# A change to a kernel

A Trainium2 kernel in Tile for eight cores. Each change is traced through the code before it is run; then its result is given, and at the end why.

## The inputs

From the reference program:

~~~python
D_MODEL = 1024
BATCH = 1
SEQ = 1024
DEPTH = 1
CHUNK = 64
Q_BLOCK = 128
EPS = 1e-6
MLSTM_HEADS = 4
MLSTM_HD = D_MODEL // MLSTM_HEADS
MLSTM_W = MLSTM_HEADS * MLSTM_HD
CONV_K = 4
DIFF_HEADS = 8
DIFF_HD = D_MODEL // (2 * DIFF_HEADS)
DIFF_W = DIFF_HEADS * 2 * DIFF_HD
RET_HEADS = 4
RET_HD = D_MODEL // RET_HEADS
RET_W = RET_HEADS * RET_HD
FFN_HIDDEN = -(-8 * D_MODEL // (3 * 256)) * 256
IN_SIZES = (MLSTM_W, MLSTM_W, MLSTM_W, MLSTM_W, MLSTM_HEADS, MLSTM_HEADS,
            DIFF_W, DIFF_W, DIFF_W,
            RET_W, RET_W, RET_W, RET_W,
            3 * D_MODEL)
N_IN = sum(IN_SIZES)
kernel_name = "hybrid_mlstm_diffattn_retention_block"
_drawn_inputs = setup_float32
def setup_float32(seed: int = 0) -> dict:
    key = jax.random.key(0)
    ks = jax.random.split(key, 16)
    f32 = jnp.float32
    def nrm(kk, shape, scale):
        return jax.random.normal(kk, shape, f32) * scale
    x = nrm(ks[0], (BATCH, SEQ, D_MODEL), 1.0)
    norm_gains = 1.0 + nrm(ks[1], (DEPTH, 4, D_MODEL), 0.05)
    w_in = nrm(ks[2], (DEPTH, D_MODEL, N_IN), D_MODEL ** -0.5)
    mlstm_conv = nrm(ks[3], (DEPTH, CONV_K, 2 * MLSTM_W), CONV_K ** -0.5)
    f_bias = jnp.broadcast_to(jnp.linspace(3.0, 6.0, MLSTM_HEADS, dtype=f32), (DEPTH, MLSTM_HEADS))
    i_bias = jnp.zeros((DEPTH, MLSTM_HEADS), f32)
    mlstm_gate_bias = jnp.stack([i_bias, f_bias], axis=1) + nrm(ks[4], (DEPTH, 2, MLSTM_HEADS), 0.1)
    diff_lambda = nrm(ks[5], (DEPTH, 4, DIFF_HD), 0.1)
    diff_subln = 1.0 + nrm(ks[6], (DEPTH, 2 * DIFF_HD), 0.05)
    w_mlstm_out = nrm(ks[7], (DEPTH, MLSTM_W, D_MODEL), MLSTM_W ** -0.5)
    w_diff_out = nrm(ks[8], (DEPTH, DIFF_W, D_MODEL), DIFF_W ** -0.5)
    w_ret_out = nrm(ks[9], (DEPTH, RET_W, D_MODEL), RET_W ** -0.5)
    w_out = nrm(ks[10], (DEPTH, D_MODEL, D_MODEL), D_MODEL ** -0.5)
    w_ffn_in = nrm(ks[11], (DEPTH, D_MODEL, 2 * FFN_HIDDEN), D_MODEL ** -0.5)
    w_ffn_out = nrm(ks[12], (DEPTH, FFN_HIDDEN, D_MODEL), FFN_HIDDEN ** -0.5)
    return {"x": x, "norm_gains": norm_gains, "w_in": w_in, "mlstm_conv": mlstm_conv,
            "mlstm_gate_bias": mlstm_gate_bias, "diff_lambda": diff_lambda,
            "diff_subln": diff_subln, "w_mlstm_out": w_mlstm_out, "w_diff_out": w_diff_out,
            "w_ret_out": w_ret_out, "w_out": w_out, "w_ffn_in": w_ffn_in,
            "w_ffn_out": w_ffn_out}
def setup_float32(seed=0):
    import zlib
    import numpy as np
    out = dict(_drawn_inputs(seed))
    spreads = {}
    factors = {}
    for name, (base, spread) in spreads.items():
        noise = np.random.default_rng([zlib.crc32(name.encode()), seed]).standard_normal(out[name].shape)
        drawn = base * np.exp(spread * noise) if base else spread * noise
        out[name] = __import__('jax').numpy.asarray(drawn.astype(out[name].dtype))
    for name, factor in factors.items():
        out[name] = (out[name] * factor).astype(out[name].dtype)
    return out
def setup_inputs():
    return {k: jnp.asarray(v).astype(jnp.bfloat16) for k, v in setup_float32(0).items()}
~~~

## The kernel

This version passes the check below.

~~~python
from contextlib import ExitStack
import ml_dtypes
import numpy as np
import concourse.bass as bass
from concourse import mybir
from concourse.kernels.custom_comms.mesh import tile_mesh_alltoall_device
from concourse.libnrt import PhysicalAddress
from concourse.replica_groups import get_dma_mask_from_physical, logical_to_physical_core_id
F32 = mybir.dt.float32
BF16 = mybir.dt.bfloat16
ALU = mybir.AluOpType
ACT = mybir.ActivationFunctionType
AX = mybir.AxisListType
D = 1024
S = 1024
P = 128
KB = D // P
NT = S // P
HID = 2816
EPS = 1e-6
GROUPS = [list(range(8))]
LAM_INIT = 0.2
NSC = 16
RT = 2.0 ** -6 / (256.0 * EPS) ** 0.5
def input_shard_spec():
    return {}
def _tables():
    sc = np.zeros((8, P, NSC), np.float32)
    for c in range(8):
        m = c < 4
        sc[c, :, 0] = 1.0 if m else 0.0
        sc[c, :, 1] = 0.0 if m else 1.0
        sc[c, :, 2] = 0.0 if m else 20.0
        sc[c, :, 3] = 0.0 if m else 8.0 * RT
        sc[c, :, 4] = 8.0 * RT if m else 0.0
        gam = 1.0 - 2.0 ** (-5.0 - (c - 4))
        sc[c, :, 5] = 0.0 if m else np.log(gam / (1.0 - gam))
        sc[c, :, 6] = 0.5 if m else 0.0
        sc[c, :, 7] = 0.0 if m else 0.5
        sc[c, :, 8] = -np.log(16.0)
        sc[c, :, 9] = 2.0 ** -6 if m else 0.0
        sc[c, :, 10] = np.log(2.0 ** -12)
    pos = np.arange(S)
    ka = np.zeros((8, 64, S), np.float32)
    qa = np.zeros((8, 64, S), np.float32)
    bd = np.zeros((8, 2, P, P), np.float32)
    q = np.arange(P)[:, None]
    k = np.arange(P)[None, :]
    for c in range(8):
        s = 2.0 ** -(c + 1)
        ka[c, 0] = s * (pos // P) * P
        ka[c, 1] = s * (pos % P)
        ka[c, 2] = 1.0
        ka[c, 3] = 1.0
        ka[c, 32] = 1.0
        qa[c, 0] = 1.0
        qa[c, 1] = 1.0
        qa[c, 2] = -s * (pos // P) * P
        qa[c, 3] = -s * (pos % P)
        cor = np.where(k > q, -2.0 * s * (k - q), 0.0)
        cor = np.where((k // 64) <= (q // 64), cor, -1e30)
        bd[c, 0] = cor
        bd[c, 1] = cor.T
    bf = ml_dtypes.bfloat16
    return sc, ka.astype(bf), qa.astype(bf), bd.astype(bf), np.eye(P).astype(bf)
def kernel(tc, ins, outs):
    nc = tc.nc
    with ExitStack() as es:
        _emit(tc, nc, ins, outs[0], es)
def _emit(tc, nc, ins, out, es):
    sc_np, ka_np, qa_np, bd_np, id_np = _tables()
    sc_d = nc.inline_tensor(sc_np)
    ka_d = nc.inline_tensor(ka_np)
    qa_d = nc.inline_tensor(qa_np)
    bd_d = nc.inline_tensor(bd_np)
    id_d = nc.inline_tensor(id_np)
    x = ins["x"][0]
    gains = ins["norm_gains"][0]
    w_in = ins["w_in"][0]
    conv = ins["mlstm_conv"][0]
    gbias = ins["mlstm_gate_bias"][0]
    dlam = ins["diff_lambda"][0]
    subln = ins["diff_subln"]
    w_outs = [ins["w_mlstm_out"][0], ins["w_diff_out"][0], ins["w_ret_out"][0]]
    w_out = ins["w_out"][0]
    w_f1 = ins["w_ffn_in"][0]
    w_f2 = ins["w_ffn_out"][0]
    pid = nc.partition_id()
    half = pid // 4
    head = pid % 4
    const = es.enter_context(tc.sbuf_pool(name="const", bufs=1))
    mem = es.enter_context(tc.sbuf_pool(name="mem", bufs=1))
    work = es.enter_context(tc.sbuf_pool(name="work", bufs=2))
    psum = es.enter_context(tc.psum_pool(name="psum", bufs=1))
    def at(kb, shape, dt, name):
        return mem.tile(shape, dt, name=name, offset=int(kb * 1024))
    turn = {"a": 0, "b": 0, "c": 0}
    def bank(kind, first, count, banks):
        n = turn[kind]
        turn[kind] += 1
        return psum.tile([P, 512 * banks], F32, name=f"ps{kind}{n}", offset=2048 * (first + n % count * banks))
    def big():
        return bank("a", 0, 2, 2)
    def single():
        return bank("c", 0, 4, 1)
    def small():
        return bank("b", 4, 4, 1)
    eng = mybir.EngineType
    es.enter_context(tc.manual_schedule(engines={eng.PE, eng.SP}))
    def cols(dst, c0, n):
        nc.sync.dma_start(out=dst, in_=w_in[:, bass.ds(c0, n)].rearrange("(k p) n -> p k n", p=P))
    xts = []
    def load_x(t):
        xt = at(131 + 2 * t, [P, D], BF16, f"x{t}")
        nc.sync.dma_start(out=xt[:], in_=x[t * P:(t + 1) * P, :])
        xts.append(xt)
    for t in range(4):
        load_x(t)
    ident = const.tile([P, P], BF16, name="ident")
    nc.scalar.dma_start(out=ident[:], in_=id_d[:, :])
    gr = const.tile([32, P], BF16, name="gr")
    nc.scalar.dma_start(out=gr[:], in_=gains.rearrange("g (k p) -> (g k) p", p=P))
    wdk = at(88.75, [P, KB, 2, P], BF16, "wdk")
    cols(wdk[:, :, 1, :], pid * 128 + 5128, 128)
    cols(wdk[:, :, 0, :], pid * 128 + 4104, 128)
    for t in range(4, NT):
        load_x(t)
    wqk = at(24, [P, KB, 2, 256], BF16, "wqk")
    lbase = pid * 256 + half * 6152
    cols(wqk[:, :, 1, :], lbase + 1024, 256)
    sc = const.tile([P, NSC], F32, name="sc")
    nc.sync.dma_start(out=sc[:], in_=sc_d[bass.ds(pid, 1), :, :].rearrange("o p n -> p (o n)"))
    cvr = const.tile([8, 256], BF16, name="cvr")
    nc.sync.dma_start(out=cvr[0:4, :], in_=conv[:, bass.ds(head * 256, 256)])
    nc.sync.dma_start(out=cvr[4:8, :], in_=conv[:, bass.ds(head * 256 + 1024, 256)])
    kaug = [at(92.75 + 2 * c, [P, S], BF16, f"kaug{c}") for c in range(2)]
    qaug = [at(96.75 + 2 * c, [P, S], BF16, f"qaug{c}") for c in range(2)]
    for c in range(2):
        lo = 64 if c == 0 else 0
        nc.sync.dma_start(out=kaug[c][lo:lo + 64, :], in_=ka_d[bass.ds(pid, 1), :, :].rearrange("o r s -> (o r) s"))
        nc.sync.dma_start(out=qaug[c][lo:lo + 64, :], in_=qa_d[bass.ds(pid, 1), :, :].rearrange("o r s -> (o r) s"))
    bd = const.tile([P, 2, P], BF16, name="bd")
    nc.sync.dma_start(out=bd[:], in_=bd_d[bass.ds(pid, 1), :, :, :].rearrange("o c p n -> p (o c) n"))
    cols(wqk[:, :, 0, :], lbase, 256)
    wvg = at(80.5, [P, KB, 516], BF16, "wvg")
    for i in range(3):
        cols(wvg[:, :, i * P:(i + 1) * P], pid * 128 + 11272 + 1024 * i, 128)
    cols(wvg[:, :, 384:512], pid * 128 + 6152, 128)
    wg = const.tile([P, KB, 8], BF16, name="wg")
    nc.sync.dma_start(out=wg[:], in_=w_in[:, 4096:4104].rearrange("(k p) n -> p k n", p=P))
    gbt = const.tile([P, 8], BF16, name="gbt")
    nc.sync.dma_start(out=gbt[:], in_=gbias.rearrange("a o -> (a o)").partition_broadcast(P))
    wvo = at(32, [P, KB, 2, 256], BF16, "wvo")
    cols(wvo[:, :, 0, :], lbase + 2048, 256)
    cols(wvo[:, :, 1, :], lbase + 3072, 256)
    lamt = const.tile([P, 4, 64], BF16, name="lamt")
    nc.sync.dma_start(out=lamt[:], in_=dlam.rearrange("a b -> (a b)").partition_broadcast(P))
    sub = const.tile([P, 1], BF16, name="sub")
    nc.sync.dma_start(out=sub[:], in_=subln.rearrange("o e -> e o"))
    slots = [0, 8, 16, 163, 24, 56, 64, 80.5, 32, 40, 48, 72, 155, 131, 139, 147]
    ring = []
    for b in (0, 2, 1):
        ring += [(w_outs[b], n * 512, 512) for n in range(2)]
    ring += [(w_out, n * 512, 512) for n in range(2)]
    for c0 in range(0, HID, 512):
        ring += [(w_f1, c0, min(512, HID - c0)), (w_f1, HID + c0, min(512, HID - c0))]
    nk2 = HID // P
    for k0 in range(0, nk2, 4):
        ring.append((None, k0, min(4, nk2 - k0)))
    wr = []
    def issue(upto):
        while len(wr) < min(upto, len(ring)):
            n = len(wr)
            w, c0, wd = ring[n]
            t = at(slots[n % len(slots)], [P, KB * 512], BF16, f"wr{n}")
            if w is None:
                v = t[:].rearrange("p (k n) -> p k n", n=1024)
                nc.sync.dma_start(out=v[:, 0:wd, :], in_=w_f2[c0 * P:(c0 + wd) * P, :].rearrange("(k p) n -> p k n", p=P))
            else:
                v = t[:].rearrange("p (k n) -> p k n", n=512)
                nc.sync.dma_start(out=v[:, :, 0:wd], in_=w[:, c0:c0 + wd].rearrange("(k p) n -> p k n", p=P))
            wr.append(v)
    used = [0]
    def done(n):
        used[0] += n
        if used[0] > 2:
            issue(len(slots) + used[0])
    issue(4)
    g1b = const.tile([P, D], BF16, name="g1b")
    nc.sync.dma_start(out=g1b[:], in_=gains[1, :].partition_broadcast(P))
    g3b = const.tile([P, D], BF16, name="g3b")
    nc.sync.dma_start(out=g3b[:], in_=gains[3, :].partition_broadcast(P))
    xo = const.tile([P, D], BF16, name="xo")
    nc.sync.dma_start(out=xo[:], in_=x[bass.ds(pid * P, P), :])
    mhalf = const.tile([P, 8], F32, name="mhalf")
    ones = const.tile([P, P], F32, name="ones")
    tri = const.tile([P, P], F32, name="tri")
    idf = const.tile([P, P], F32, name="idf")
    vd = at(100.75, [P, NT, 132], BF16, "vd")
    nm = at(102.875, [P, NT, P], BF16, "nm")
    gT = const.tile([P, 32], F32, name="gT")
    hT = at(40, [P, KB, S], BF16, "hT")
    ss = const.tile([P, NT], F32, name="ss")
    def rsqrt(dst, src, scale, eps_):
        n = src.shape[-1]
        nc.vector.tensor_scalar(dst, src, scale, eps_, ALU.mult, ALU.add)
        nc.gpsimd.tensor_tensor(dst, dst, mhalf[:, 0:n], ALU.pow)
    def sq(t, on_act):
        jk = at(56 + 2 * t, [P, D], BF16, f"junk{t}")
        if on_act:
            nc.scalar.activation(jk[:], xts[t][:], ACT.Square, accum_out=ss[:, t:t + 1])
        else:
            nc.vector.tensor_tensor_reduce(
                out=jk[:], in0=xts[t][:], in1=xts[t][:], scale=1.0, scalar=0.0,
                op0=ALU.mult, op1=ALU.add, accum_out=ss[:, t:t + 1])
    def scale_x(t, e):
        e.tensor_scalar(xts[t][:], xts[t][:], ss[:, t:t + 1], None, ALU.mult)
    def tr_x(g):
        for k in range(KB):
            ps = small()
            psb = ps[:].bitcast(BF16)
            for j in range(4):
                nc.tensor.transpose(psb[:, j * P:(j + 1) * P], xts[g * 4 + j][:, k * P:(k + 1) * P], ident[:])
            dst = hT[:, k, g * 512:(g + 1) * 512]
            if k % 2 == 1:
                nc.scalar.mul(dst, psb[:, 0:512], gT[:, k:k + 1])
            else:
                nc.vector.tensor_scalar(dst, psb[:, 0:512], gT[:, k:k + 1], None, ALU.mult)
    def proj_half(ps, w, n):
        for k in range(KB):
            nc.tensor.matmul(ps, w(k), hT[:, k, n * 512:(n + 1) * 512], start=(k == 0), stop=(k == KB - 1))
    def diff_qk(n, which):
        sl_ = slice(n * 512, (n + 1) * 512)
        ps = small()
        proj_half(ps[:], lambda k: wdk[:, k, which, :], n)
        if which == 1:
            nc.scalar.copy(kaug[0][0:64, sl_], ps[0:64, :])
            nc.vector.tensor_copy(kaug[1][64:128, sl_], ps[64:128, :])
        else:
            nc.scalar.mul(qaug[0][0:64, sl_], ps[0:64, :], 0.125)
            nc.vector.tensor_scalar(qaug[1][64:128, sl_], ps[64:128, :], 0.125, None, ALU.mult)
    def warm(n, w, r):
        ps = small()
        for _ in range(n):
            nc.tensor.matmul(ps[:, 0:512], w, r, start=True, stop=True)
    with tc.manual_schedule(engines={eng.Activation, eng.DVE, eng.Pool}):
        nc.gpsimd.memset(mhalf[:], -0.5)
        nc.gpsimd.memset(nm[:], 0.0)
        nc.gpsimd.memset(ones[:], 1.0)
        nc.gpsimd.memset(vd[:, :, 128:132], 1.0)
        nc.gpsimd.affine_select(out=tri[:], in_=ones[:], pattern=[[1, P]], compare_op=ALU.is_ge,
                                fill=0.0, base=0, channel_multiplier=-1)
        nc.gpsimd.tensor_copy(idf[:], ident[:])
        gps = small()
        gpsb = gps[:].bitcast(BF16)
        warm(5, nm[:, 0, :], nm[:, 0:4, :].rearrange("p a b -> p (a b)"))
        nc.tensor.transpose(gpsb[:, 0:32], gr[:], ident[0:32, 0:32])
        warm(14, nm[:, 0, :], nm[:, 0:4, :].rearrange("p a b -> p (a b)"))
        sq(0, True)
        sq(1, False)
        sq(2, True)
        sq(3, False)
        rsqrt(ss[:, 0:4], ss[:, 0:4], 1.0 / D, EPS)
        for t in range(4):
            scale_x(t, nc.vector)
        nc.vector.tensor_copy(gT[:], gpsb[:, 0:32])
        tr_x(0)
        sq(4, True)
        sq(5, False)
        diff_qk(0, 1)
        sq(6, True)
        sq(7, False)
        diff_qk(0, 0)
        rsqrt(ss[:, 4:8], ss[:, 4:8], 1.0 / D, EPS)
        scale_x(4, nc.vector)
        scale_x(5, nc.vector)
        scale_x(6, nc.vector)
        nc.scalar.mul(xts[7][:], xts[7][:], ss[:, 7:8])
    gi = const.tile([P, NT, 2], F32, name="gi")
    bias = const.tile([P, 2], F32, name="bias")
    lf = const.tile([P, NT], F32, name="lf")
    lt = const.tile([P, NT], F32, name="lt")
    pre = const.tile([P, NT + 1], F32, name="pre")
    Fc = const.tile([P, NT], F32, name="Fc")
    uc = const.tile([P, NT], F32, name="uc")
    ub = const.tile([P, NT], F32, name="ub")
    mc = const.tile([P, NT], F32, name="mc")
    enm = const.tile([P, NT], F32, name="enm")
    c8 = const.tile([NT, P], F32, name="c8")
    pm = const.tile([P, NT + 1], F32, name="pm")
    tl = const.tile([P, NT], F32, name="tl")
    Mb = at(121, [P, S], F32, "Mb")
    one = ones[:, 0:1]
    nc.gpsimd.tensor_copy(wvg[:, :, 512:513], wg[:, :, bass.ds(head, 1)])
    nc.gpsimd.tensor_copy(wvg[:, :, 513:514], wg[:, :, bass.ds(head + 4, 1)])
    for i in range(2):
        nc.gpsimd.tensor_copy(bias[:, i:i + 1], gbt[:, bass.ds(head + 4 * i, 1)])
    nc.gpsimd.tensor_scalar(bias[:], bias[:], sc[:, 0:1], None, ALU.mult)
    nc.gpsimd.tensor_add(bias[:, 1:2], bias[:, 1:2], sc[:, 5:6])
    nc.gpsimd.memset(pre[:, 0:1], 0.0)
    nc.gpsimd.memset(pm[:, 0:1], 0.0)
    rows = {}
    def row_a():
        nc.vector.tensor_scalar(lf[:], gi[:, :, 1], sc[:, 0:1], bias[:, 1:2], ALU.mult, ALU.add)
        nc.scalar.activation(lt[:], lf[:], ACT.Abs)
        nc.scalar.activation(lt[:], lt[:], ACT.Exp, scale=-1.0)
        nc.scalar.activation(lt[:], lt[:], ACT.Ln, bias=1.0)
        nc.vector.scalar_tensor_tensor(out=lf[:], in0=lf[:], scalar=0.0, in1=lt[:], op0=ALU.min, op1=ALU.subtract)
        nc.vector.tensor_tensor_scan(out=pre[:, 1:NT + 1], data0=one.to_broadcast([P, NT]), data1=lf[:], initial=0.0,
                                     op0=ALU.mult, op1=ALU.add)
        nc.vector.tensor_scalar(uc[:], gi[:, :, 0], sc[:, 0:1], bias[:, 0:1], ALU.mult, ALU.add)
    def row_b():
        ps = small()
        nc.tensor.matmul(ps[:, 0:NT], tri[:], lf[:], start=True, stop=False)
        nc.tensor.matmul(ps[:, 0:NT], ones[:], pre[:, 0:NT], start=False, stop=True)
        nc.vector.tensor_sub(uc[:], uc[:], ps[:, 0:NT])
        nc.vector.tensor_copy(Fc[:], ps[:, 0:NT])
    def row_c():
        ps = small()
        nc.tensor.matmul(ps[0:NT, 0:P], uc[:], idf[:], start=True, stop=True)
        nc.vector.tensor_tensor_scan(out=c8[:], data0=one[0:NT].to_broadcast([NT, P]), data1=ps[0:NT, 0:P], initial=0.0,
                                     op0=ALU.mult, op1=ALU.max)
        nc.vector.tensor_scalar(ub[:], uc[:], -float(np.log(16.0)), None, ALU.add)
    c3 = const.tile([72, P], BF16, name="c3")
    id3 = const.tile([72, NT], BF16, name="id3")
    cr = const.tile([NT, P], F32, name="cr")
    nc.gpsimd.memset(c3[:], 0.0)
    nc.gpsimd.tensor_add(id3[:], ident[0:72, 0:8], ident[0:72, 32:40])
    nc.gpsimd.tensor_add(id3[:], id3[:], ident[0:72, 64:72])
    def row_split():
        nc.vector.tensor_copy(c3[0:8, :], c8[:])
        nc.vector.tensor_sub(cr[:], c8[:], c3[0:8, :])
        nc.vector.tensor_copy(c3[32:40, :], cr[:])
        nc.vector.tensor_copy(c3b[:], cr[:])
        nc.vector.tensor_sub(cr[:], cr[:], c3b[:])
        nc.vector.tensor_copy(c3[64:72, :], cr[:])
    c3b = const.tile([NT, P], BF16, name="c3b")
    def row_d():
        mb = [small(), small()]
        for j in range(NT):
            nc.tensor.matmul(mb[j // 4][:, j % 4 * P:(j % 4 + 1) * P], id3[:, j:j + 1].to_broadcast([72, P]), c3[:], start=True, stop=True)
        ps = small()
        nc.tensor.matmul(ps[:, 0:NT], c8[:], idf[0:NT, 0:NT], start=True, stop=True)
        mv = [m[:].rearrange("p (j n) -> p j n", n=P) for m in mb]
        for n in range(2):
            nc.vector.tensor_copy(tl[:, n * 4:n * 4 + 4], mv[n][:, :, P - 1])
        nc.vector.tensor_tensor_scan(out=pm[:, 1:NT + 1], data0=tl[:], data1=tl[:], initial=0.0, op0=ALU.max, op1=ALU.max)
        for n in range(2):
            nc.vector.tensor_tensor(Mb[:, n * 512:(n + 1) * 512].rearrange("p (j n) -> p j n", n=P), mv[n],
                                    pm[:, n * 4:n * 4 + 4].unsqueeze(2).to_broadcast([P, 4, P]), ALU.max)
        nc.vector.tensor_tensor(mc[:], ps[:, 0:NT], pm[:, 0:NT], ALU.max)
        nc.vector.tensor_add(mc[:], mc[:], Fc[:])
        nc.scalar.activation(enm[:], mc[:], ACT.Exp, scale=-2.0, bias=sc[:, 10:11])
    taps = const.tile([P, 2, 2, 4], F32, name="taps")
    cps = small()
    cpsb = cps[:].bitcast(BF16)
    for h in range(2):
        nc.tensor.transpose(cpsb[:, h * 8:(h + 1) * 8], cvr[:, h * P:(h + 1) * P], ident[0:8, 0:8])
    nc.vector.tensor_scalar(taps[:].rearrange("p a b c -> p (a b c)"), cpsb[:, 0:16], sc[:, 6:7], None, ALU.mult)
    nc.vector.tensor_scalar(taps[:, :, :, 3], taps[:, :, :, 3], sc[:, 7:8], None, ALU.add)
    lp = const.tile([P, 2, 64], F32, name="lp")
    nc.gpsimd.tensor_mul(lp[:], lamt[:, 0:4:2, :], lamt[:, 1:4:2, :])
    ls = const.tile([P, 2], F32, name="ls")
    nc.vector.reduce_sum(ls[:], lp[:], AX.X)
    nc.scalar.activation(ls[:], ls[:], ACT.Exp)
    nlam = const.tile([P, 1], F32, name="nlam")
    nc.vector.tensor_scalar(nlam[:], ls[:, 1:2], ls[:, 0:1], -LAM_INIT, ALU.subtract, ALU.add)
    sub8 = const.tile([P, 1], F32, name="sub8")
    nc.vector.tensor_scalar(sub8[:], sub[:], 1.0 - LAM_INIT, None, ALU.mult)
    lin = {}
    def lin_qk(b, h, ns=(0, 1)):
        if 0 in ns:
            raw = at(72 + 2.25 * h, [P, S + 4], BF16, f"raw{b}{h}")
            nc.gpsimd.memset(raw[:, 0:4], 0.0)
            lin[b, h] = raw, at(56 + 4 * h, [P, S], F32, f"acc{b}{h}")
        raw, acc = lin[b, h]
        for n in ns:
            ps = small()
            proj_half(ps[:], lambda k: wqk[:, k, b, h * P:(h + 1) * P], n)
            nc.scalar.copy(raw[:, 4 + n * 512:516 + n * 512], ps[:])
            nc.scalar.mul(acc[:, n * 512:(n + 1) * 512], ps[:], taps[:, h, b, 3:4])
        if 1 not in ns:
            return
        for j in range(3):
            nc.vector.scalar_tensor_tensor(out=acc[:], in0=raw[:, j + 1:j + 1 + S], scalar=taps[:, h, b, j:j + 1],
                                           in1=acc[:], op0=ALU.mult, op1=ALU.add)
        lin[b, h] = acc
    def lin_act(b, h):
        acc = lin[b, h]
        th = at(64 + 4 * h, [P, S], F32, f"th{b}{h}")
        nc.scalar.activation(th[:], acc[:], ACT.Tanh, scale=sc[:, 0:1], bias=sc[:, 2:3])
        dst = at(104.875 + 4 * b + 2 * h, [P, S], BF16, f"lin{b}{h}")
        nc.vector.scalar_tensor_tensor(out=dst[:], in0=th[:], scalar=1.0, in1=acc[:], op0=ALU.add, op1=ALU.mult)
        lin[b, h] = dst
    tgs = at(156, [P, NT, 384], BF16, "tgs")
    def vd_gates(t):
        pg, pv = small(), small()
        for k in range(KB):
            h = hT[:, k, t * P:(t + 1) * P]
            nc.tensor.matmul(pg[:, 0:384], h, wvg[:, k, 0:384], start=(k == 0), stop=(k == KB - 1))
            nc.tensor.matmul(pv[:, 0:130], h, wvg[:, k, 384:514], start=(k == 0), stop=(k == KB - 1))
        nc.vector.tensor_copy(vd[:, t, 0:P], pv[:, 0:128])
        nc.vector.tensor_copy(gi[:, t, :], pv[:, 128:130])
        nc.scalar.activation(tgs[:, t, :], pg[:, 0:384], ACT.Tanh, scale=0.5)
    vl = at(112.875, [P, NT, 260], BF16, "vl")
    nc.vector.tensor_copy(vl[:, :, 256:257], sc[:, 9:10].to_broadcast([P, NT, 1]))
    og = at(117, [P, NT, 256], BF16, "og")
    vops = {}
    def lin_vo_half(t, g):
        if g == 0:
            vops[t] = small()
        ps = vops[t]
        for k in range(g * 4, g * 4 + 4):
            nc.tensor.matmul(ps[:], hT[:, k, t * P:(t + 1) * P], wvo[:, k, :, :].rearrange("p a b -> p (a b)"),
                             start=(k == 0), stop=(k == KB - 1))
        if g == 0:
            return
        nc.scalar.copy(vl[:, t, 0:256], ps[:, 0:256])
        tz = at(76.5 + t % 2, [P, 256], F32, f"tz{t}")
        nc.scalar.activation(tz[:], ps[:, 256:512], ACT.Tanh, scale=0.5)
        zz = at(78.5 + t % 2, [P, 256], F32, f"zz{t}")
        nc.vector.tensor_scalar(zz[:], ps[:, 256:512], sc[:, 3:4], sc[:, 4:5], ALU.mult, ALU.add)
        nc.vector.scalar_tensor_tensor(out=og[:, t, :], in0=tz[:], scalar=1.0, in1=zz[:], op0=ALU.add, op1=ALU.mult)
    mrow = [96, 32]
    def row_max(i, c):
        ps = big()
        w = (i + 1) * P
        for n in range(0, w, 512):
            e = min(n + 512, w)
            last = e == w
            nc.tensor.matmul(ps[:, n:e], qaug[c][:, i * P:(i + 1) * P], kaug[c][:, n:e], start=True, stop=not last)
            if last:
                nc.tensor.matmul(ps[:, i * P:w], ident[:], bd[:, 0, :], start=False, stop=True)
        nc.vector.tensor_reduce(nm[:, i, mrow[c]:mrow[c] + 1], ps[:, 0:w], AX.X, ALU.max, negate=True)
    def max_rows(g):
        ps = small()
        for j in range(4):
            nc.tensor.matmul(ps[:, j * P:(j + 1) * P], nm[:, g * 4 + j, :], ident[:], start=True, stop=True)
        nc.vector.tensor_copy(qaug[0][96:97, g * 512:(g + 1) * 512], ps[96:97, :])
        nc.scalar.copy(qaug[1][32:33, g * 512:(g + 1) * 512], ps[32:33, :])
    def chunks(j):
        a = j * P
        r = []
        while a < S:
            e = min(S, (a // 512 + 1) * 512)
            r.append((a, e))
            a = e
        return r
    poff = [0.25 * sum(NT - i for i in range(j)) for j in range(NT)]
    pd = [[None] * NT, [None] * NT]
    pl = [None] * NT
    late = [False]
    def score_bank(j):
        if j < 4:
            return big(), 0
        return (single() if late[0] else small()), 512
    def diff_scores(j, c):
        ps, o = score_bank(j)
        for a, e in chunks(j):
            first = a == j * P
            nc.tensor.matmul(ps[:, a - o:e - o], kaug[c][:, j * P:(j + 1) * P], qaug[c][:, a:e], start=True, stop=not first)
            if first:
                nc.tensor.matmul(ps[:, a - o:a - o + P], ident[:], bd[:, 1, :], start=False, stop=True)
        pd[c][j] = at(131 + 9 * c + poff[j], [P, S - j * P], BF16, f"pd{c}_{j}")
        nc.scalar.activation(pd[c][j][:], ps[:, j * P - o:S - o], ACT.Exp)
    def lin_scores(j):
        ps, o = score_bank(j)
        for a, e in chunks(j):
            for h in range(2):
                nc.tensor.matmul(ps[:, a - o:e - o], lin[1, h][:, j * P:(j + 1) * P], lin[0, h][:, a:e], start=(h == 0), stop=(h == 1))
        wt = at(158 + 2 * (j % 2), [P, S], BF16, f"wt{j}")
        dg = work.tile([P, P], F32, name="dg")
        nc.vector.tensor_scalar(dg[:], Mb[:, j * P:(j + 1) * P], uc[:, j:j + 1], 0.0, ALU.subtract, ALU.max)
        nc.scalar.activation(dg[:], dg[:], ACT.Exp, scale=-1.0, bias=sc[:, 8:9])
        nc.gpsimd.affine_select(out=wt[:, j * P:(j + 1) * P], in_=dg[:], pattern=[[1, P]], compare_op=ALU.is_ge,
                                fill=0.0, base=0, channel_multiplier=-1)
        if j < NT - 1:
            nc.scalar.activation(wt[:, (j + 1) * P:S], Mb[:, (j + 1) * P:S], ACT.Exp, scale=-1.0, bias=ub[:, j:j + 1])
        pl[j] = at(149 + poff[j], [P, S - j * P], BF16, f"pl{j}")
        nc.vector.tensor_mul(pl[j][:], ps[:, j * P - o:S - o], wt[:, j * P:S])
    sd = at(125, [P, NT, P], BF16, "sd")
    oa = at(88.75, [P, NT, P], F32, "oa")
    so_d = const.tile([P, NT], F32, name="so_d")
    dparts = {}
    def diff_values(i):
        ps = single()
        for c in range(2):
            for j in range(i + 1):
                nc.tensor.matmul(ps[:, c * 256:c * 256 + 129], pd[c][j][:, (i - j) * P:(i - j + 1) * P], vd[:, j, 0:129],
                                 start=(j == 0), stop=(j == i))
        rr = work.tile([P, 2], F32, name=f"rr{i % 2}")
        nc.vector.reciprocal(rr[:], ps[:, 0:512].rearrange("p (c n) -> p c n", c=2)[:, :, 128])
        o1 = work.tile([P, P], F32, name=f"o1{i % 2}")
        nc.vector.tensor_scalar(rr[:, 1:2], rr[:, 1:2], nlam[:], None, ALU.mult)
        nc.scalar.mul(o1[:], ps[:, 256:384], rr[:, 1:2])
        dparts[i] = (ps, rr, o1)
    def diff_fin(i):
        ps, rr, o1 = dparts[i]
        nc.vector.scalar_tensor_tensor(out=oa[:, i, :], in0=ps[:, 0:128], scalar=rr[:, 0:1], in1=o1[:], op0=ALU.mult, op1=ALU.add)
        jk = work.tile([P, P], BF16, name="jk2")
        nc.scalar.activation(jk[:], oa[:, i, :], ACT.Square, accum_out=so_d[:, i:i + 1])
    hds = [None] * 4
    def diff_norm(g):
        s2 = slice(g * 2, g * 2 + 2)
        rsqrt(so_d[:, s2], so_d[:, s2], 1.0 / P, EPS)
    def diff_scale(g):
        hd = work.tile([P, 2, P], BF16, name=f"hd{g % 2}")
        for d in range(2):
            nc.scalar.mul(hd[:, d, :], oa[:, g * 2 + d, :], so_d[:, g * 2 + d:g * 2 + d + 1])
        hds[g] = hd
    def diff_transpose(g):
        tp = single()
        tpb = tp[:].bitcast(BF16)
        for j in range(2):
            nc.tensor.transpose(tpb[:, j * P:(j + 1) * P], hds[g][:, j, :], ident[:])
        nc.vector.tensor_scalar(sd[:, g * 2:g * 2 + 2, :].rearrange("p a b -> p (a b)"), tpb[:, 0:256], sub8[:], None, ALU.mult)
    sl = at(127, [P, NT, 256], BF16, "sl")
    hms = [None] * NT
    parts = {}
    def lin_values(i):
        ps = small()
        for j in range(i + 1):
            nc.tensor.matmul(ps[:, 0:257], pl[j][:, (i - j) * P:(i - j + 1) * P], vl[:, j, 0:257],
                             start=(j == 0), stop=(j == i))
        dn = work.tile([P, 1], F32, name="dn")
        nc.vector.tensor_scalar(dn[:], ps[:, 256:257], ps[:, 256:257], enm[:, i:i + 1], ALU.mult, ALU.max)
        jk = work.tile([P, 256], BF16, name="jk3")
        so = work.tile([P, 1], F32, name=f"so2{i % 2}")
        nc.scalar.activation(jk[:], ps[:, 0:256], ACT.Square, scale=RT, accum_out=so[:])
        nc.gpsimd.tensor_add(so[:], so[:], dn[:])
        nc.gpsimd.tensor_tensor(so[:], so[:], mhalf[:, 0:1], ALU.pow)
        parts[i] = (ps, so)
    def lin_fin(i):
        ps, so = parts[i]
        hm = const.tile([P, 256], BF16, name=f"hm{i % 4}")
        nc.vector.scalar_tensor_tensor(out=hm[:], in0=ps[:, 0:256], scalar=so[:], in1=og[:, i, :], op0=ALU.mult, op1=ALU.mult)
        hms[i] = hm
    def lin_transpose(i):
        tp = single()
        tpb = tp[:].bitcast(BF16)
        for d in range(2):
            for h in range(2):
                o = (d * 2 + h) * P
                nc.tensor.transpose(tpb[:, o:o + P], hms[i + d][:, h * P:(h + 1) * P], ident[:])
        nc.scalar.copy(sl[:, i:i + 2, :].rearrange("p a b -> p (a b)"), tpb[:, 0:512])
    rd = const.tile([P, 8, P], BF16, name="rd")
    rl = const.tile([P, 8, 256], BF16, name="rl")
    tgr = const.tile([P, 8, 384], BF16, name="tgr")
    gate = const.tile([1, 8], BF16, name="gate")
    if True:
        lin_qk(1, 0, (0,))
        with tc.manual_schedule(engines={eng.Activation, eng.DVE}):
            tr_x(1)
        diff_qk(1, 1)
        diff_qk(1, 0)
        lin_qk(1, 0, (1,))
        vd_gates(0)
        lin_act(1, 0)
        row_max(0, 0)
        vd_gates(1)
        row_max(0, 1)
        lin_qk(1, 1)
        row_max(1, 0)
        vd_gates(2)
        lin_act(1, 1)
        row_max(1, 1)
        vd_gates(3)
        row_max(2, 0)
        row_max(2, 1)
        lin_qk(0, 0)
        row_max(3, 0)
        vd_gates(4)
        lin_act(0, 0)
        row_max(3, 1)
        vd_gates(5)
        row_max(4, 0)
        lin_qk(0, 1)
        issue(5)
        max_rows(0)
        row_max(4, 1)
        vd_gates(6)
        lin_act(0, 1)
        row_max(5, 0)
        vd_gates(7)
        row_a()
        tile_mesh_alltoall_device(tc, tgr[:], tgs[:], replica_groups=GROUPS)
        issue(8)
        row_max(5, 1)
        lin_vo_half(0, 0)
        row_max(6, 0)
        lin_vo_half(0, 1)
        row_max(6, 1)
        lin_vo_half(1, 0)
        row_max(7, 0)
        lin_vo_half(1, 1)
        row_max(7, 1)
        row_b()
        lin_vo_half(2, 0)
        max_rows(1)
        lin_vo_half(2, 1)
        row_c()
        row_split()
        lin_vo_half(3, 0)
        diff_scores(0, 0)
        row_d()
        lin_vo_half(3, 1)
        diff_scores(0, 1)
        for t in range(4, 8):
            if t > 4:
                lin_scores(2 * (t - 5) + 1)
            lin_vo_half(t, 0)
            diff_scores(t - 3, 0)
            diff_scores(t - 3, 1)
            lin_vo_half(t, 1)
            lin_scores(2 * (t - 4))
        lin_scores(7)
        issue(12)
        late[0] = True
        hs = ExitStack()
        heads = hs.enter_context(tc.collective(replica_groups=GROUPS, shared_outs=[rl[:], rd[:]], sems=2))
        A2A = "R P S F -> S P R F"
        hs.enter_context(tc.manual_schedule(engines={eng.Activation, eng.DVE, eng.Pool}))
        lin_values(0)
        diff_scores(5, 0)
        diff_scores(5, 1)
        lin_values(1)
        diff_scores(6, 0)
        diff_scores(6, 1)
        lin_values(2)
        lin_fin(0)
        diff_scores(7, 0)
        diff_scores(7, 1)
        lin_values(3)
        lin_fin(1)
        diff_values(0)
        lin_values(4)
        lin_fin(2)
        lin_transpose(0)
        diff_fin(0)
        lin_values(5)
        lin_fin(3)
        diff_values(1)
        lin_values(6)
        lin_fin(4)
        diff_fin(1)
        lin_transpose(2)
        lin_values(7)
        lin_fin(5)
        diff_values(2)
        lin_transpose(4)
        lin_fin(6)
        diff_fin(2)
        diff_values(3)
        lin_fin(7)
        diff_values(4)
        lin_transpose(6)
        heads.remote_dma_broadcast_einops(rl[:], sl[:], remote_sem=heads.sems[0], rearrange=A2A)
        diff_norm(0)
        diff_fin(3)
        diff_norm(1)
        diff_scale(0)
        diff_fin(4)
        diff_values(5)
        diff_scale(1)
        diff_fin(5)
        diff_norm(2)
        diff_values(6)
        diff_transpose(0)
        diff_fin(6)
        diff_values(7)
        diff_transpose(1)
        diff_scale(2)
        diff_fin(7)
        diff_norm(3)
        heads.wait_inc(heads.sems[0], 16, acquire=[rl[:]])
        nc.sync.dma_start(out=gate[:], in_=rl[0:1, 0, 0:8])
        issue(13)
        diff_scale(3)
        yb = at(92.75, [P, 3, D], BF16, "yb")
        yT = at(98.75, [P, KB, P], BF16, "yT")
        def branch(b, lhs, w0, between=None):
            for n in range(2):
                w = wr[w0 + n]
                ps = small()
                for k in range(KB):
                    if between and (n, k) in between:
                        between[n, k]()
                    nc.tensor.matmul(ps[:], lhs(k), w[:, k, :], start=(k == 0), stop=(k == KB - 1))
                done(1)
                nc.vector.scalar_tensor_tensor(
                    out=yb[:, b, n * 512:(n + 1) * 512].rearrange("p (c n) -> p c n", n=P),
                    in0=tgr[:, n * 4:n * 4 + 4, b * P:(b + 1) * P], scalar=1.0,
                    in1=ps[:].rearrange("p (c n) -> p c n", n=P), op0=ALU.add, op1=ALU.mult)
                if b == 2:
                    c = slice(n * 512, (n + 1) * 512)
                    nc.vector.tensor_add(yb[:, 0, c], yb[:, 0, c], yb[:, 2, c])
        def diff_end():
            diff_transpose(3)
            heads.remote_dma_broadcast_einops(rd[:], sd[:], remote_sem=heads.sems[1], rearrange=A2A)
            heads.wait_inc(heads.sems[1], 16, acquire=[rd[:]])
            nc.sync.dma_start(out=gate[:], in_=rd[0:1, 0, 0:8])
            issue(len(slots) + used[0])
        branch(0, lambda k: rl[:, k // 2, (k % 2) * P:(k % 2 + 1) * P], 0, {(1, 0): lambda: diff_transpose(2)})
        branch(2, lambda k: rl[:, 4 + k // 2, (k % 2) * P:(k % 2 + 1) * P], 2, {(0, 1): diff_end})
        hs.close()
        branch(1, lambda k: rd[:, k, :], 4)
        for n in range(2):
            ps = small()
            for kk in range(4):
                k = n * 4 + kk
                for m, b in enumerate((0, 1)):
                    nc.tensor.matmul(ps[:, kk * P:(kk + 1) * P], yb[:, b, k * P:(k + 1) * P], ident[:], start=(m == 0), stop=(m == 1))
            f = nc.scalar.mul if n == 0 else nc.vector.tensor_scalar_mul
            f(yT[:, n * 4:(n + 1) * 4, :].rearrange("p a b -> p (a b)"), ps[:], 0.5)
        njk = [0]
        def sumsq(dst, src, eng):
            njk[0] += 1
            jk = at(100.75 + njk[0] % 4, [P, 512], BF16, f"jks{njk[0]}")[:, 0:src.shape[-1]]
            if eng == 0:
                nc.scalar.activation(jk, src, ACT.Square, accum_out=dst)
            else:
                nc.vector.tensor_tensor_reduce(out=jk, in0=src, in1=src, scale=1.0, scalar=0.0, op0=ALU.mult, op1=ALU.add, accum_out=dst)
        def rstd(parts, name):
            r = work.tile([P, 1], F32, name=name)
            nc.vector.tensor_scalar(r[:], parts[:, 0:1], 1.0 / D, EPS, ALU.mult, ALU.add)
            for i in range(1, parts.shape[-1]):
                nc.vector.tensor_scalar(r[:], parts[:, i:i + 1], 1.0 / D, r[:], ALU.mult, ALU.add)
            nc.gpsimd.tensor_tensor(r[:], r[:], mhalf[:, 0:1], ALU.pow)
            return r
        x1 = at(104.875, [P, D], F32, "x1o")
        h2T = at(110.875, [P, KB, P], BF16, "h2To")
        yg = at(118.5, [P, D], BF16, "ygo")
        dr = at(120.5, [P, P], BF16, "dr")
        s1 = work.tile([P, 2], F32, name="s1")
        s2 = work.tile([P, 2], F32, name="s2")
        yps = []
        order = es.enter_context(ExitStack())
        order.enter_context(tc.manual_schedule(engines={eng.Activation, eng.DVE, eng.Pool}))
        for n in range(2):
            w = wr[6 + n]
            ps = small()
            yps.append(ps)
            for k in range(KB):
                nc.tensor.matmul(ps[:], yT[:, k, :], w[:, k, :], start=(k == 0), stop=(k == KB - 1))
            done(1)
            sumsq(s1[:, n:n + 1], ps[:], 0)
            if n == 0:
                nc.vector.tensor_mul(yg[:, 0:512], ps[:], g1b[:, 0:512])
        r1 = rstd(s1, "r1")
        nc.vector.tensor_mul(yg[:, 512:1024], yps[1][:], g1b[:, 512:1024])
        nc.vector.tensor_scalar(dr[:], ident[:], r1[:], None, ALU.mult)
        xps = [small(), small()]
        for k in range(KB):
            nc.tensor.matmul(xps[k // 4][:, k % 4 * P:(k % 4 + 1) * P], xo[:, k * P:(k + 1) * P], ident[:], start=(k % 4 == 0), stop=False,
                             skip_group_check=True)
        warm(3, ident[:], g1b[:, 0:512])
        for n in range(2):
            for kk in range(4):
                k = n * 4 + kk
                nc.tensor.matmul(xps[n][:, kk * P:(kk + 1) * P], yg[:, k * P:(k + 1) * P], dr[:], start=False, stop=(kk == 3),
                                 skip_group_check=True)
        nc.vector.tensor_mul(h2T[:, 0:4, :], xps[0][:].rearrange("p (k n) -> p k n", n=P),
                             gT[:, 16:20].unsqueeze(2).to_broadcast([P, 4, P]))
        for kk in range(4):
            nc.scalar.mul(h2T[:, 4 + kk, :], xps[1][:, kk * P:(kk + 1) * P], gT[:, 20 + kk:21 + kk])
        for n in range(2):
            c = slice(n * 512, (n + 1) * 512)
            nc.vector.scalar_tensor_tensor(out=x1[:, c], in0=yg[:, c], scalar=r1[:], in1=xo[:, c], op0=ALU.mult, op1=ALU.add)
            sumsq(s2[:, n:n + 1], x1[:, c], 0)
        r2 = rstd(s2, "r2")
        r2h = work.tile([P, 1], F32, name="r2h")
        nc.vector.tensor_scalar(r2h[:], r2[:], 0.5, None, ALU.mult)
        r2q = work.tile([P, 1], F32, name="r2q")
        nc.vector.tensor_mul(r2q[:], r2h[:], r2[:])
        order.close()
        fT = at(112.875, [P, nk2, P], BF16, "fTo")
        pend = []
        def ffn_transpose(bank=small):
            f, k0, nb = pend.pop(0)
            tp = bank()
            tpb = tp[:].bitcast(BF16)
            for j in range(nb):
                nc.tensor.transpose(tpb[:, j * P:(j + 1) * P], f[:, j * P:(j + 1) * P], ident[:])
            nc.scalar.copy(fT[:, k0:k0 + nb, :].rearrange("p a b -> p (a b)"), tpb[:, 0:nb * P])
        c0 = 0
        while c0 < HID:
            n = min(512, HID - c0)
            ib_ = c0 // 512
            wa, wu = wr[8 + 2 * ib_], wr[9 + 2 * ib_]
            ps = big()
            if c0 == 0:
                warm(3, ident[:], g1b[:, 0:512])
            for k in range(KB):
                nc.tensor.matmul(ps[:, 0:n], h2T[:, k, :], wa[:, k, 0:n], start=(k == 0), stop=(k == KB - 1))
            for k in range(KB):
                if k == 4 and pend and c0 + 512 < HID:
                    ffn_transpose()
                nc.tensor.matmul(ps[:, 512:512 + n], h2T[:, k, :], wu[:, k, 0:n], start=(k == 0), stop=(k == KB - 1))
            done(2)
            th = at(124.5 + 2 * (ib_ % 2), [P, 512], F32, f"fth{ib_}")
            nc.scalar.activation(th[:, 0:n], ps[:, 0:n], ACT.Tanh, scale=r2h[:])
            nc.vector.scalar_tensor_tensor(out=th[:, 0:n], in0=th[:, 0:n], scalar=1.0, in1=ps[:, 0:n], op0=ALU.add, op1=ALU.mult)
            f = at(128.5 + ib_ % 2, [P, 512], BF16, f"ff{ib_}")
            nc.vector.scalar_tensor_tensor(out=f[:, 0:n], in0=th[:, 0:n], scalar=r2q[:], in1=ps[:, 512:512 + n], op0=ALU.mult, op1=ALU.mult)
            pend.append((f, c0 // P, n // P))
            c0 += n
        w2 = wr[20:26]
        res = at(122.5, [P, D], BF16, "reso")
        s3 = work.tile([P, 3], F32, name="s3")
        fg = at(92.75, [P, D], F32, "fgo")
        cuts = [(0, 512), (512, 768), (768, 1024)]
        ffps = [small() for _ in cuts]
        def f2(n, k0, k1):
            a, e = cuts[n]
            for k in range(k0, k1):
                nc.tensor.matmul(ffps[n][:, 0:e - a], fT[:, k, :], w2[k // 4][:, k % 4, a:e], start=(k == 0), stop=(k == nk2 - 1))
        f2(0, 0, 8)
        ffn_transpose(single)
        f2(0, 8, 16)
        f2(1, 0, 8)
        f2(0, 16, 20)
        ffn_transpose(single)
        f2(1, 8, 16)
        f2(0, 20, nk2)
        f2(1, 16, nk2)
        f2(2, 0, nk2)
        def scaled(n):
            a, e = cuts[n]
            nc.vector.tensor_mul(fg[:, a:e], ffps[n][:, 0:e - a], g3b[:, a:e])
        for n, (a, e) in enumerate(cuts):
            sumsq(s3[:, n:n + 1], ffps[n][:, 0:e - a], 0)
            if n < 2:
                scaled(n)
        r3 = rstd(s3, "r3")
        scaled(2)
        for n in range(2):
            c = slice(n * 512, (n + 1) * 512)
            nc.vector.scalar_tensor_tensor(out=res[:, c], in0=fg[:, c], scalar=r3[:], in1=x1[:, c], op0=ALU.mult, op1=ALU.add)
    halves = [slice(n * 512, (n + 1) * 512) for n in range(2)]
    ev0 = [at(r, [P, 512], BF16, f"every{r}") for r in range(7)]
    ev1 = [at(7, [P, 3, 512], BF16, "every7"), at(10, [P, 4, 512], BF16, "every8")]
    order = (1, 2, 4, 5, 6, 3, 7)
    def land(r, n):
        if n == 0:
            return ev0[r - 1][:]
        return ev1[0][:, r - 1, :] if r < 4 else ev1[1][:, r - 4, :]
    with tc.collective(replica_groups=GROUPS, shared_outs=[e[:] for e in ev0 + ev1], sems=14) as cc:
        for arm in tc.SwitchCoreId([eng.Pool]):
            rank = arm.logical % 8
            first = arm.logical - rank
            core = [logical_to_physical_core_id(first + r, arm.node_id_4, trn_type="TRN2") for r in range(8)]
            assert core[rank] == arm.pa.phys, (core, rank, arm.pa.phys)
            mask = [get_dma_mask_from_physical(core[r], core[0]) for r in range(8)]
            if rank == 0:
                cc.wait_entry_barrier(synchronizes=[e[:] for e in ev0 + ev1])
                for n in range(2):
                    for r in order if n == 0 else range(1, 8):
                        cc.wait_inc(cc.sems[2 * r - 2 + n], mask[r].bit_count(), acquire=[land(r, n)])
            else:
                to = PhysicalAddress.from_phys(core[0], node_id=arm.node_id_4)
                for n in range(2):
                    cc.remote_dma(land(rank, n), res[:, halves[n]], remote_sem=cc.sems[2 * rank - 2 + n], pid=to.pnc,
                                  routing_id=to.rid, dma_engine_mask=mask[rank])
    with tc.If(pid == 0):
        nc.sync.dma_start(out=out[0, 0:P, halves[0]], in_=res[:, halves[0]])
        for i, r in enumerate(order):
            e = nc.scalar if i % 2 == 0 else nc.sync
            e.dma_start(out=out[0, r * P:(r + 1) * P, halves[0]], in_=land(r, 0))
        nc.sync.dma_start(out=out[0, 0:P, halves[1]], in_=res[:, halves[1]])
        nc.scalar.dma_start(out=out[0, P:4 * P, halves[1]].rearrange("(r p) f -> p r f", p=P), in_=ev1[0][:])
        nc.sync.dma_start(out=out[0, 4 * P:S, halves[1]].rearrange("(r p) f -> p r f", p=P), in_=ev1[1][:])
~~~

## The check

Each version is built for the chip and then run in the instruction-level simulator with its race detector on. The run must end, and the outputs must be finite and agree with the reference within bounds. A version can fail by a data race, a semaphore race, a deadlock, NaN or inf, wrong values, a read of memory that it has not written, or a refusal by the build. The simulator fills memory that was never written with NaN and refuses most reads of bytes that still belong to an earlier tile. Tile gives a tile its slot at its first write; tiles of one tag take their slots in the order in which the code first writes them, while other ready work may be reordered; a deadlock over slots is found when the kernel is built. The race detector takes semaphore waits and drains, with what follows from them, as order. Queue order serves between TensorE's matmuls and transposes, except in the row-tile case below; on another engine it does not order a compute instruction's write after an earlier compute instruction's read, whatever the distance. It also counts as data races, when nothing orders them, two engines on one PSUM bank and 32-partition quadrant, reads included; two matmuls from different row tiles of one tiling mode into one bank and quadrant; and two Pool instructions in which different Q7 cores both read or both write the same 16 partitions, the cores being counted from each operand's start partition. A wait on an engine's compute instruction covers its earlier compute instructions. Most reads of SBUF or PSUM bytes last written under another tensor's name are refused, padding included.

## Change 1, to the kernel above

~~~diff
--- before.py
+++ after.py
@@ -205,27 +205,34 @@
         n = src.shape[-1]
         nc.vector.tensor_scalar(dst, src, scale, eps_, ALU.mult, ALU.add)
         nc.gpsimd.tensor_tensor(dst, dst, mhalf[:, 0:n], ALU.pow)
-    def sq(t, on_act):
+    CUT = 528
+    ssv = const.tile([P, NT], F32, name="ssv")
+    diag = at(81, [P, NT, P], BF16, "diag")
+    def sq(t):
         jk = at(56 + 2 * t, [P, D], BF16, f"junk{t}")
+        nc.scalar.activation(jk[:, CUT:D], xts[t][:, CUT:D], ACT.Square, scale=D ** -0.5, accum_out=ss[:, t:t + 1])
+        nc.vector.tensor_tensor_reduce(
+            out=jk[:, 0:CUT], in0=xts[t][:, 0:CUT], in1=xts[t][:, 0:CUT], scale=1.0 / D, scalar=EPS,
+            op0=ALU.mult, op1=ALU.add, accum_out=ssv[:, t:t + 1])
+    def norm_x(a, e):
+        nc.gpsimd.tensor_add(ss[:, a:e], ss[:, a:e], ssv[:, a:e])
+        nc.gpsimd.tensor_tensor(ss[:, a:e], ss[:, a:e], mhalf[:, 0:e - a], ALU.pow)
+    def diag_x(t, on_act=False):
         if on_act:
-            nc.scalar.activation(jk[:], xts[t][:], ACT.Square, accum_out=ss[:, t:t + 1])
+            nc.scalar.mul(diag[:, t, :], ident[:], ss[:, t:t + 1])
         else:
-            nc.vector.tensor_tensor_reduce(
-                out=jk[:], in0=xts[t][:], in1=xts[t][:], scale=1.0, scalar=0.0,
-                op0=ALU.mult, op1=ALU.add, accum_out=ss[:, t:t + 1])
-    def scale_x(t, e):
-        e.tensor_scalar(xts[t][:], xts[t][:], ss[:, t:t + 1], None, ALU.mult)
+            nc.vector.tensor_scalar(diag[:, t, :], ident[:], ss[:, t:t + 1], None, ALU.mult)
     def tr_x(g):
         for k in range(KB):
             ps = small()
-            psb = ps[:].bitcast(BF16)
             for j in range(4):
-                nc.tensor.transpose(psb[:, j * P:(j + 1) * P], xts[g * 4 + j][:, k * P:(k + 1) * P], ident[:])
+                t = g * 4 + j
+                nc.tensor.matmul(ps[:, j * P:(j + 1) * P], xts[t][:, k * P:(k + 1) * P], diag[:, t, :], start=True, stop=True)
             dst = hT[:, k, g * 512:(g + 1) * 512]
             if k % 2 == 1:
-                nc.scalar.mul(dst, psb[:, 0:512], gT[:, k:k + 1])
+                nc.scalar.mul(dst, ps[:], gT[:, k:k + 1])
             else:
-                nc.vector.tensor_scalar(dst, psb[:, 0:512], gT[:, k:k + 1], None, ALU.mult)
+                nc.vector.tensor_scalar(dst, ps[:], gT[:, k:k + 1], None, ALU.mult)
     def proj_half(ps, w, n):
         for k in range(KB):
             nc.tensor.matmul(ps, w(k), hT[:, k, n * 512:(n + 1) * 512], start=(k == 0), stop=(k == KB - 1))
@@ -255,27 +262,26 @@
         gpsb = gps[:].bitcast(BF16)
         warm(5, nm[:, 0, :], nm[:, 0:4, :].rearrange("p a b -> p (a b)"))
         nc.tensor.transpose(gpsb[:, 0:32], gr[:], ident[0:32, 0:32])
-        warm(14, nm[:, 0, :], nm[:, 0:4, :].rearrange("p a b -> p (a b)"))
-        sq(0, True)
-        sq(1, False)
-        sq(2, True)
-        sq(3, False)
-        rsqrt(ss[:, 0:4], ss[:, 0:4], 1.0 / D, EPS)
+        warm(7, nm[:, 0, :], nm[:, 0:4, :].rearrange("p a b -> p (a b)"))
+        sq(0)
+        sq(1)
+        sq(2)
+        norm_x(0, 3)
+        sq(3)
+        norm_x(3, 4)
+        nc.vector.tensor_copy(gT[:], gpsb[:, 0:32])
         for t in range(4):
-            scale_x(t, nc.vector)
-        nc.vector.tensor_copy(gT[:], gpsb[:, 0:32])
+            diag_x(t, t == 2)
         tr_x(0)
-        sq(4, True)
-        sq(5, False)
+        sq(4)
+        sq(5)
         diff_qk(0, 1)
-        sq(6, True)
-        sq(7, False)
+        sq(6)
+        sq(7)
+        norm_x(4, 8)
         diff_qk(0, 0)
-        rsqrt(ss[:, 4:8], ss[:, 4:8], 1.0 / D, EPS)
-        scale_x(4, nc.vector)
-        scale_x(5, nc.vector)
-        scale_x(6, nc.vector)
-        nc.scalar.mul(xts[7][:], xts[7][:], ss[:, 7:8])
+        for t in range(4, 8):
+            diag_x(t)
     gi = const.tile([P, NT, 2], F32, name="gi")
     bias = const.tile([P, 2], F32, name="bias")
     lf = const.tile([P, NT], F32, name="lf")
~~~

### Trace

1. The hunks, in order.
 - Helpers: new `CUT = 528`. `ssv` is `const`, [128,8] F32, 32 bytes per partition. `diag` is `at(81, [P, NT, P], BF16)`, in the `mem` pool at a fixed offset.
 - `sq(t)` splits each x tile between ScalarE (columns 528..1023 into `ss`) and VectorE (columns 0..527 into `ssv`), both writing `junk{t}`.
 - `norm_x(a, e)`: two Pool operations on `ss` and `ssv`. `diag_x(t)` writes `diag[:, t, :]` from `ident` and `ss`; `scale_x` is gone.
 - `tr_x(g)`: the bf16 transposes into half a bank become matmuls against `diag` into a whole F32 bank, which is then read as `ps[:]`.
 - Startup: `warm(14)` becomes `warm(7)`; `norm_x(0, 3)`, `norm_x(3, 4)` and `norm_x(4, 8)` replace two `rsqrt` calls; `diag_x` covers t = 0..7, on ScalarE for t = 2.

2. Arithmetic of `sq` and `norm_x`. ScalarE computes Square(x·D^-0.5) = x²/D and sums columns 528..1023, 496 of them. VectorE sums x·x/D over columns 0..527 with `scalar=EPS`. In the passing form `scalar=0.0` held the same place, as the starting value of the sum. If EPS starts the sum once, `ss + ssv` is mean(x²) + EPS. If it entered each product it would add 528·1e-6, about 0.05 %, which is harmless beside bf16. `pow` with -0.5 then gives the reciprocal root. The value closes.

3. Operands of that part. Both accumulators are F32 in SBUF. The two junk writes cover disjoint columns of one tile. `ss[:, t:t+1]` and `ssv[:, t:t+1]` are written for t = 0, 1, 2 before `norm_x(0, 3)`, for t = 3 before `norm_x(3, 4)`, and for t = 4..7 before `norm_x(4, 8)`. `mhalf[:, 0:e - a]` is 3, 1 and 4 columns of an 8-column tile set by `nc.gpsimd.memset(mhalf[:], -0.5)`. The Pool add and the Pool pow use the same partitions on the same cores, and Tile supplies the waits. Nothing here touches PSUM from Pool.

4. `tr_x` by value. `matmul(ps[:, j*P:(j+1)*P], xts[t][:, k*P:(k+1)*P], diag[:, t, :], start=True, stop=True)` gives x_block.T @ diag, the transpose with column s multiplied by the norm of row s. Both operands are bf16 with K = 128. Rounding the norm to bf16 in `diag` is of the size of the earlier rounding of scaled x. Trips: k = 0, j = 0 writes columns 0..127, and j = 3 writes 384..511; k = 7 does the same in another bank.

5. Do four `start=True` groups in one bank spoil each other? The Trainium skill's PSUM page says a `first_mm` clears only the bits of the bank, not data, and that packed outputs which do not accumulate are fine. Each of the four is a single matmul that is both start and stop, so nothing later adds. The bank is 512 fp32, 2 KiB, and the output fills it exactly. The evacuations read F32 with the bitcast gone, matching what was written. `small()` is called as often as before: once for `gps`, once for each `warm`, eight times for each `tr_x`. The bank rotation is unchanged.

6. Who owns the bytes of `diag`? Offset 81 KiB is byte 82944. Its size is 8·128·2 = 2048, so it spans 82944..84992. `wvg = at(80.5, [P, KB, 516], BF16, "wvg")` starts at byte 82432 and holds 8·516·2 = 8256 bytes, up to 90688. The whole of `diag` lies inside `wvg`. In elements of 2 bytes, `diag` covers 256..1279 of `wvg`, which is k = 0 from column 256, all of k = 1, and k = 2 up to column 247.

7. Is `wvg` dead when `diag` is written? Its first writes come earlier in the code, on the SP queue, whose order is fixed by `es.enter_context(tc.manual_schedule(engines={eng.PE, eng.SP}))`: `cols(wvg[:, :, i * P:(i + 1) * P], ...)` for i = 0, 1, 2, then `cols(wvg[:, :, 384:512], ...)`. None of the DMAs ahead of them depends on compute. So `wvg` holds its bytes from its first DMA.

8. Its last uses come after `diag`. After the startup block stand `nc.gpsimd.tensor_copy(wvg[:, :, 512:513], wg[...])` and the same for 513:514. Then `vd_gates(t)`, t = 0..7, reads `wvg[:, k, 0:384]` and `wvg[:, k, 384:514]`. `wvg` is therefore live across the whole life of `diag`, from `diag_x(0)` to the last matmul of `tr_x(1)`.

9. Follow the wait. `diag` can have its place only when the overlapping tile is released, and a release depends on all accessors of the tile, `vd_gates(7)` included.
 - `vd_gates(7)` reads `hT[:, k, 896:1024]`, which is written by `tr_x(1)`.
 - `tr_x(1)` reads `diag[:, 4..7, :]`.
 - On TensorE, held in code order, `tr_x(0)` also stands before every `vd_gates` and reads `diag[:, 0, :]`.
 So the first write of `diag`, in `diag_x(0)`, waits for the release of `wvg`; that waits for `vd_gates(7)`, which waits for `tr_x`, which waits for `diag_x(0)`. This is a cycle.

10. Can the order be turned round, with `diag` placed first and `wvg` after it? That needs the SP DMAs of `wvg` to be held behind `tr_x(1)`. They come earlier in the code, have no operand to wait for, and sit after about twenty quick DMA issues. `diag_x(0)` needs x loaded, `sq(0)` to `sq(2)` and two Pool operations first. Nothing printed holds the DMAs back, so `wvg` takes the bytes first.

11. If the overlap were instead let through, `diag_x` would overwrite columns of `wvg` for k = 0..2, and `vd_gates(0)` would read bytes last written under the name `diag`, which the check refuses. Either branch fails; the slot wait is met first, at build.

12. Other places, briefly. `junk{t}` at 56 + 2t reaches 72 KiB for t = 7, as before. `ssv` adds 32 bytes. `gT` is copied before `tr_x(0)`, and `tr_x` reads it. `nc.scalar.mul(diag[:, t, :], ident[:], ss[:, t:t + 1])` has the form already used in `nc.scalar.mul(dst, psb[:, 0:512], gT[:, k:k + 1])`. `rsqrt` remains defined and is used by `diff_norm`. All of these close.

13. Weighing. The arithmetic, the PSUM use and the operands hold. The one fault is the offset of `diag`, inside a weight tile that is loaded earlier and read later. It does not depend on timing, given the fixed SP and TensorE order. The forecast is a slot deadlock found at build; the lesser possibility is the refused read of another tile's bytes.

Verdict before the run: it deadlocks (chance of passing: 5 in 100).

### Result

The version deadlocked.

~~~text
concourse.bass_interp.DeadlockException: Deadlock detected!
Tile raw00_637 (needed by I-638, InstMemset from kernel.py::380) is waiting for a slot of tag 'offset=73728 bytes=2080 bufs=1 align_bytes=32' of pool 'mem' (bufs=1); all of that tag's slots are held by raw10_392.
Tile raw01_724 (needed by I-725, InstMemset from kernel.py::380) is waiting for a slot of tag 'offset=76032 bytes=2080 bufs=1 align_bytes=32' of pool 'mem' (bufs=1); all of that tag's slots are held by raw11_547.
Tile diag_201 (needed by I-245, InstActivation from kernel.py::222) is waiting for a slot of tag 'offset=82944 bytes=2048 bufs=1 align_bytes=32' of pool 'mem' (bufs=1); live tiles on the bytes of that tag's free slots: wvg_161.
Tile wr4_752 (needed by I-753, InstDMACopy from kernel.py::181) is waiting for a slot of tag 'offset=24576 bytes=8192 bufs=1 align_bytes=32' of pool 'mem' (bufs=1); all of that tag's slots are held by wqk_143.
If the tiles on a line above must be live at the same time, raise bufs= for their tag or give some of them another tag.
If tiles on the same bytes must be live at the same time, give one of them other bytes, for example with offset= or a larger ring window.
Core 0, ins I-244, InstTensorScalarPtr from kernel.py::224 deadlocked waiting for instruction I-243, InstTensorScalarPtr from kernel.py::224 to start in instruction I-244
Core 0, ins I-246, InstTensorScalarPtr from kernel.py::224 deadlocked waiting for instruction I-244, InstTensorScalarPtr from kernel.py::224 to start in instruction I-246
Core 0, ins I-248, InstMatmult from kernel.py::230 deadlocked waiting for instruction I-243, InstTensorScalarPtr from kernel.py::224 to complete in instruction I-248
Core 0, ins I-249, InstMatmult from kernel.py::230 deadlocked waiting for instruction I-244, InstTensorScalarPtr from kernel.py::224 to complete in instruction I-249
[cut]
~~~

## Trying a fix

Steps 6 to 9 found it: `diag_201`, needed by I-245 at offset 82944 for 2048 bytes, waits on live `wvg_161`. `raw00_637`, `raw01_724` and `wr4_752` wait behind it. The repair needs bytes free until `tr_x(1)`; 125 KiB stays unused until `sd`, long after.

~~~diff
--- before.py
+++ after.py
@@ -208,5 +208,5 @@
     CUT = 528
     ssv = const.tile([P, NT], F32, name="ssv")
-    diag = at(81, [P, NT, P], BF16, "diag")
+    diag = at(125, [P, NT, P], BF16, "diag")
     def sq(t):
         jk = at(56 + 2 * t, [P, D], BF16, f"junk{t}")
~~~

At 125 KiB, `diag` ends at 127, between `Mb` (121 to 125) and `sl` (127 to 131). Its next owner, `sd`, has the same size and is first written in `diff_transpose(0)`, after `tr_x(1)`, so its wait closes no cycle. The pool grows by nothing. What remains is a hidden fault in the split sums or in the F32 evacuation; both traced clean, so passing is likely. Chance of passing: 91 in 100.

The patched version passed the check.

The run confirms the cure: `diag` at 125 KiB builds and passes, with the split sums and matmuls kept; it was not run on a chip. It gives up no part of the change and adds no order before `sd`. Only the offset of `diag` differs, so the `raw00`, `raw01` and `wr4` waits needed no cure of their own. By the offsets, another place is 76.5 KiB, which stays unused until `tz0`; it was not tried.

## Why change 1 failed

The rule comes from the message: a tile cannot take bytes on which another tile is live. It becomes a cycle when any access that the live tile's release waits for must itself wait for the new tile, through data or through a fixed engine order. In the starting kernel `scale_x` worked in place on `xts`, so no tile claimed bytes of `wvg` before `wr7`, which `issue(8)` issues after `vd_gates(7)`.

On a chip. The build stops while the instructions are being ordered, so no program exists and nothing reaches a chip.

The trace in hindsight. The forecast was right. Step 6 decided it by placing `diag` inside `wvg`, and step 9 closed the cycle through `vd_gates(7)` and `tr_x`.

Step 9 follows `diag_x(0)`; the slot line names I-245, an activation and so likely the ScalarE call for t = 2, and the wait of I-243 itself is not printed. The result settles step 10: `wvg` was live first. Step 11's refused read is hypothetical, not run, and cannot arise in the patched version, where `diag` does not overlap `wvg`. Steps 2 to 5 are supported by the patched version, which keeps that arithmetic.

To carry over. When a change adds a tile at a fixed offset, compute its byte range against every tile placed there, and check whether one that is live there has any access, not only its last read, that must wait for the new tile through data or engine order. When moving it, recheck the tiles at the new place as well.
